# A change to a kernel

A Trainium2 kernel in Tile for eight cores. Each change is traced through the code before it is run; then its result is given, and at the end why.

## The inputs

From the reference program:

~~~python
D_MODEL = 1024
BATCH = 1
SEQ = 256
DEPTH = 1
HEAD_DIM = 64
NSA_HEADS = 8
NSA_KV_GROUPS = 2
NSA_REP = NSA_HEADS // NSA_KV_GROUPS
CMP_BLOCK = 32
CMP_STRIDE = 16
CMP_HIDDEN = 128
SLC_BLOCK = 64
SLC_TOP = 16
NSA_WINDOW = 512
NSA_QBLOCK = 64
FORCE_SCORE = 1.0e4
DIL_CONFIGS = ((128, 1), (512, 4), (2048, 16))
DIL_GROUPS = 3
DIL_HEADS_PER_GROUP = 4
DIL_HEADS = DIL_GROUPS * DIL_HEADS_PER_GROUP
DIL_QBLOCK = 128
D_FF = 2816
CONV_WIDTH = 3
RMS_EPS = 1e-6
NEG_INF = -1e30
D_IN = (NSA_HEADS * HEAD_DIM + 6 * NSA_KV_GROUPS * HEAD_DIM + 3 * NSA_HEADS
        + 3 * DIL_HEADS * HEAD_DIM + 2 * D_MODEL)
kernel_name = "hybrid_nsa_dilated_gated_merge"
_drawn_inputs = setup_float32
def setup_float32(seed: int = 0) -> dict:
    key = jax.random.key(0)
    ks = jax.random.split(key, 20)
    f = jnp.float32
    dh = HEAD_DIM
    def nrm(k, shape, scale):
        return jax.random.normal(k, shape, f) * scale
    return {
        "x": jax.random.normal(ks[0], (BATCH, SEQ, D_MODEL), f),
        "g_mix": 1.0 + nrm(ks[1], (DEPTH, D_MODEL), 0.01),
        "w_in": nrm(ks[2], (DEPTH, D_MODEL, D_IN), D_MODEL ** -0.5),
        "pe_cmp_k": nrm(ks[3], (DEPTH, CMP_BLOCK, dh), 0.1),
        "w_cmp_k1": nrm(ks[4], (DEPTH, CMP_BLOCK * dh, CMP_HIDDEN), (CMP_BLOCK * dh) ** -0.5),
        "w_cmp_k2": nrm(ks[5], (DEPTH, CMP_HIDDEN, dh), CMP_HIDDEN ** -0.5),
        "pe_cmp_v": nrm(ks[6], (DEPTH, CMP_BLOCK, dh), 0.1),
        "w_cmp_v1": nrm(ks[7], (DEPTH, CMP_BLOCK * dh, CMP_HIDDEN), (CMP_BLOCK * dh) ** -0.5),
        "w_cmp_v2": nrm(ks[8], (DEPTH, CMP_HIDDEN, dh), CMP_HIDDEN ** -0.5),
        "w_proj_nsa": nrm(ks[9], (DEPTH, NSA_HEADS * dh, D_MODEL), (NSA_HEADS * dh) ** -0.5),
        "w_proj_dil": nrm(ks[10], (DEPTH, DIL_HEADS_PER_GROUP * dh, D_MODEL), (DIL_HEADS_PER_GROUP * dh) ** -0.5),
        "w_out": nrm(ks[11], (DEPTH, D_MODEL, D_MODEL), D_MODEL ** -0.5),
        "g_ffn": 1.0 + nrm(ks[12], (DEPTH, D_MODEL), 0.01),
        "w_up": nrm(ks[13], (DEPTH, D_MODEL, 2 * D_FF), D_MODEL ** -0.5),
        "conv_w": nrm(ks[14], (DEPTH, CONV_WIDTH, D_FF), CONV_WIDTH ** -0.5),
        "conv_b": nrm(ks[15], (DEPTH, D_FF), 0.01),
        "w_down": nrm(ks[16], (DEPTH, D_FF, D_MODEL), D_FF ** -0.5),
        "g_final": 1.0 + nrm(ks[17], (D_MODEL,), 0.01),
    }
def setup_float32(seed=0):
    import zlib
    import numpy as np
    out = dict(_drawn_inputs(seed))
    spreads = {}
    factors = {'g_mix': 8.0,
     'pe_cmp_k': 8.0,
     'pe_cmp_v': 9.743,
     'g_ffn': 30.866,
     'conv_b': 41.613,
     'g_final': 33.064}
    for name, (base, spread) in spreads.items():
        noise = np.random.default_rng([zlib.crc32(name.encode()), seed]).standard_normal(out[name].shape)
        drawn = base * np.exp(spread * noise) if base else spread * noise
        out[name] = __import__('jax').numpy.asarray(drawn.astype(out[name].dtype))
    for name, factor in factors.items():
        out[name] = (out[name] * factor).astype(out[name].dtype)
    return out
def setup_inputs():
    return {k: jnp.asarray(v).astype(jnp.bfloat16) for k, v in setup_float32(0).items()}
~~~

## The kernel

This version passes the check below. Parts that the changes do not touch are left out, as marked.

~~~python
import ml_dtypes
import numpy as np
import concourse.bass as bass
from concourse import mybir
BF = mybir.dt.bfloat16
FH = mybir.dt.float16
F32 = mybir.dt.float32
ACTF = mybir.ActivationFunctionType
ALU = mybir.AluOpType
AX = mybir.AxisListType
GROUPS = [list(range(8))]
BIG = 1.0e30
EPS = 1e-6
DIL = ((128, 1), (512, 4), (2048, 16))
DBASE = 1304
def input_shard_spec():
    ax = ("core_a", "core_b", "hbm")
    return {
        "w_cmp_k1": (None, ax[1:], None),
        "w_cmp_v1": (None, ax[1:], None),
        "pe_cmp_k": (None, ax[1:], None),
        "pe_cmp_v": (None, ax[1:], None),
# ... lines 23 to 31 left out
def _tables():
# ... lines 33 to 36 left out
    md = np.zeros((2, 128, 3, 256))
# ... lines 38 to 48 left out
    tab = np.zeros((8, 128, 20), np.float32)
    dil_sl = (2.0 ** (-8.0 * np.arange(1, 13) / 12)).astype(np.float32).reshape(3, 4)
    for c in range(8):
        p = c // 2
        for i in range(2):
            tab[c, :, i] = -(2.0 ** -(2 * p + i + 1))
        for g in range(3):
            hi = np.float32(ml_dtypes.bfloat16(dil_sl[g, p]))
            tab[c, :, 2 + 2 * g] = -hi
            tab[c, :, 3 + 2 * g] = -np.float32(ml_dtypes.bfloat16(dil_sl[g, p] - hi))
        tab[c, :, 8:12] = cval
        for j in range(4):
            tab[c, 32 * j:32 * j + 32, 13 + 2 * (j % 2) + j // 2] = 0.5
# ... lines 62 to 64 left out
def kernel(tc, ins, outs):
    nc = tc.nc
    V, A, T, G, S = nc.vector, nc.scalar, nc.tensor, nc.gpsimd, nc.sync
# ... lines 68 to 73 left out
    idb_d = nc.inline_tensor(np.eye(128).astype(ml_dtypes.bfloat16), name="t_idb")
    idh_d = nc.inline_tensor(np.eye(128).astype(np.float16), name="t_idh")
    pid = S.partition_id()
    pp = pid // 2
    ss = pid % 2
    gg = pid // 4
# ... lines 80 to 86 left out
    with tc.sbuf_pool(name="sb", bufs=1) as sb, tc.psum_pool(name="ps", bufs=1) as psp:
        def st(name, shape, dt=BF):
            return sb.tile(shape, dt, name=name)
        def ps(shape, dt=F32, tag="ps", bufs=5):
            return psp.tile(shape, dt, name=tag, tag=tag, bufs=bufs)
        def ld(name, shape, src, dt=BF, eng=S):
            t = st(name, shape, dt)
            eng.dma_start(out=t[:], in_=src)
            return t
        xin = ins["x"][0].rearrange("(t p) d -> p t d", p=128)
        win = ins["w_in"][0].rearrange("(p k) c -> p k c", p=128)
        x_sb = st("x_sb", [128, 2, 1024])
        S.dma_start(out=x_sb[:, 0, :], in_=xin[:, 0, :])
        A.dma_start(out=x_sb[:, 1, :], in_=xin[:, 1, :])
        eps = st("eps", [128, 1], F32)
        V.memset(eps[:], EPS)
        dmy = st("dmy", [128, 8], F32)
        A.activation(dmy[:, 0:1], eps[:], ACTF.Exp)
        idh = ld("idh", [128, 128], idh_d[:, :], FH, A)
        gmix_b = ld("gmix_b", [128, 8], ins["g_mix"][0].rearrange("(p k) -> p k", p=128), BF, A)
        wcb = st("wcb", [128, 8, 2, 64])
        S.dma_start(out=wcb[:, :, 0, :], in_=win[:, :, bass.ds(512 + gg * 64, 64)])
        S.dma_start(out=wcb[:, :, 1, :], in_=win[:, :, bass.ds(640 + gg * 64, 64)])
        tab = ld("tab", [128, 20], tab_d[bass.ds(pid, 1), :, :].rearrange("o p c -> (o p) c"), F32)
# ... lines 111 to 124 left out
        md = st("md", [128, 3, 256])
        S.dma_start(out=md[:], in_=md_d[bass.ds(ss, 1), :, :, :].rearrange("o p g k -> (o p) g k"))
        w2 = {n: ld("w2" + n, [128, 64], ins[f"w_cmp_{n}2"][0]) for n in "kv"}
        mcmp = ld("mcmp", [128, 4, 32], mcmp_d[:, :, :])
        def after(dma, what):
            tc.add_manual_dep(dma.ins, what.ins.name, mybir.DependencyInfo(mybir.DependencyClass.Sync, mybir.DependencyReason.DATA),
                              reason="late load")
        wvg = st("wvg", [128, 8, 134])
        S.dma_start(out=wvg[:, :, 128:134], in_=win[:, :, bass.ds(1280 + pp * 6, 6)])
        wm = st("wm", [128, 8, 2, 128])
        cwr = st("cwr", [4, 352])
        wup = st("wup", [128, 8, 2, 352])
        wupi = ins["w_up"][0].rearrange("(k p) c -> p k c", p=128)
        def load_wup(h, j):
            return S.dma_start(out=wup[:, 2 * h:2 * h + 2, j, :], in_=wupi[:, 2 * h:2 * h + 2, bass.ds(2816 * j + pid * 352, 352)])
        def loads_mid(what):
            after(S.dma_start(out=wvg[:, :, 0:64], in_=win[:, :, bass.ds(896 + ss * 256 + gg * 64, 64)]), what)
            S.dma_start(out=wvg[:, :, 64:128], in_=win[:, :, bass.ds(DBASE + 2048 + pp * 64, 64)])
            for j in (1, 0):
                for h in range(2):
                    S.dma_start(out=wm[:, 4 * h:4 * h + 4, j, :], in_=win[:, 4 * h:4 * h + 4, bass.ds(3608 + 1024 * j + pid * 128, 128)])
            idb = ld("idb", [128, 128], idb_d[:, :])
            wdl = ld("wdl", [64, 4, 128], ins["w_proj_dil"][0].rearrange("(k p) c -> p k c", p=64))
            wna = ld("wna", [128, 4, 128], ins["w_proj_nsa"][0].rearrange("(k p) c -> p k c", p=128))
            gffn_b = ld("gffn_b", [128, 1], ins["g_ffn"][0].rearrange("(p o) -> p o", o=1))
            S.dma_start(out=cwr[0:3, :], in_=ins["conv_w"][0])
            S.dma_start(out=cwr[3:4, :], in_=ins["conv_b"][:, :])
            xs = ld("xs", [128, 2, 128], xin[:, :, bass.ds(pid * 128, 128)])
            wo = st("wo", [128, 8, 128])
            wo_src = ins["w_out"][0].rearrange("(k p) c -> p k c", p=128)
            for h in range(2):
                S.dma_start(out=wo[:, 4 * h:4 * h + 4, :], in_=wo_src[:, 4 * h:4 * h + 4, :])
            for j in range(2):
                load_wup(0, j)
            return idb, wdl, wna, gffn_b, xs, wo
        GC = st("GC", [128, 8, 30], F32)
        GD = st("GD", [64, 8, 256], FH)
        G1b = st("G1b", [64, 8, 128])
# ... lines 163 to 165 left out
        GS = st("GS", [128, 8, 2], F32)
        G4 = [st(f"G4_{i}", [128, 8, 256]) for i in range(2)] + [st(f"G4_{2 + t}", [96, 8, 128]) for t in range(2)]
        GF = [st(f"GF_{t}", [128, 8, 1], F32) for t in range(2)]
        G5 = [st(f"G5_{t}", [128, 8, 128]) for t in range(2)]
        every = [GC, GD, G1b, *G1, *G2, *G3, GS, *G4, *GF, *G5]
        with tc.collective(replica_groups=GROUPS, shared_outs=[e[:] for e in every], sems=len(every)) as cc:
            sems = iter(cc.sems)
            def gather(dst, payload):
                sem = next(sems)
                cc.remote_dma_broadcast_einops(dst[:], payload, remote_sem=sem, repeat="R p f -> S p R f")
                cc.wait_inc(sem, 16, acquire=[dst[:]])
            def a2a(dst, payload):
                sem = next(sems)
                cc.remote_dma_broadcast_einops(dst[:], payload, remote_sem=sem, rearrange="R P S F -> S P R F")
                cc.wait_inc(sem, 16, acquire=[dst[:]])
            def warm(n, src, w=256, tag="ps"):
                j = ps([128, 256], tag=tag, bufs=5 if tag == "ps" else 1)
                for _ in range(n):
                    T.matmul(j[:, 0:w], src[:, 0:128], src[:, 0:w], start=True, stop=True)
            E = mybir.EngineType
# ... lines 186 to 202 left out
            hdv = st("hdv", [128, 4, 32])
            ones = st("ones", [128, 128])
            onesh = st("onesh", [128, 128], FH)
            usb = st("usb", [128, 3, 258])
            z8 = st("z8", [128, 8], F32)
            junk_a = st("junk_a", [128, 2, 512])
            junk_v = st("junk_v", [128, 2, 512])
# ... lines 210 to 214 left out
            for t in range(2):
                A.activation(junk_a[:, t, :], x_sb[:, t, 0:512], ACTF.Square, scale=1.0 / 32, accum_out=sqa[:, t:t + 1])
                V.scalar_tensor_tensor(junk_v[:, t, :], x_sb[:, t, 512:1024], 1.0 / 1024, x_sb[:, t, 512:1024], ALU.mult, ALU.mult,
                                       accum_out=sqv[:, t:t + 1])
                V.scalar_tensor_tensor(sq[:, t:t + 1], sqv[:, t:t + 1], EPS, sqa[:, t:t + 1], ALU.add, ALU.add)
                G.tensor_tensor(rs1[:, t:t + 1], sq[:, t:t + 1], nhalf[:, 0:1], ALU.pow)
                if t == 0:
                    V.tensor_copy(gmix[:], gmix_b[:])
            for t in range(2):
                V.tensor_scalar(Drs[:, t, :], idh[:], rs1[:, t:t + 1], None, ALU.mult)
            G.memset(hdk[:], 0.0)
            G.memset(hdv[:], 0.0)
            G.memset(Vp[:], 0.0)
            G.memset(ones[:], 1.0 / 1024)
            G.memset(onesh[:], 1.0)
            G.memset(usb[:, :, 0:2], 0.0)
            G.memset(z8[:], 0.0)
            hT = st("hT", [128, 8, 256], FH)
            pt = [ps([128, 2, 256]) for _ in range(5)]
            where = ((0, 0), (0, 1), (1, 0), (1, 1), (2, 0), (2, 1), (3, 0), (4, 0))
            for t in range(2):
                for k in range(8):
                    T.matmul(pt[where[k][0]][:, where[k][1], t * 128:(t + 1) * 128], x_sb[:, t, k::8], Drs[:, t, :], start=True, stop=True, skip_group_check=True)
            for k in range(8):
                src = pt[where[k][0]][:, where[k][1], :]
                if k in (2, 3, 6):
                    A.activation(hT[:, k, :], src, ACTF.Copy, scale=gmix[:, k:k + 1])
                else:
                    V.tensor_scalar(hT[:, k, :], src, gmix[:, k:k + 1], None, ALU.mult)
            warm(8, wrm, tag="acc")
            pe_ps = ps([128, 8])
            T.matmul(pe_ps[:], pe_b[:], idh[0:8, 0:8], start=True, stop=True)
            pe = st("pe", [128, 8], F32)
            A.activation(pe[:], pe_ps[:], ACTF.Copy)
            def proj(out_ap, w_of_k):
                for n, k in enumerate((0, 2, 1, 3, 4, 6, 5, 7)):
                    T.matmul(out_ap, w_of_k(k), hT[:, k, :], start=(n == 0), stop=(n == 7))
            def projh(out_ap, w_of_k, t):
                for n, k in enumerate((0, 2, 1, 3, 4, 6, 5, 7)):
                    T.matmul(out_ap, w_of_k(k), hT[:, k, t * 128:(t + 1) * 128], start=(n == 0), stop=(n == 7))
            X = st("X", [128, 8, 15], FH)
            pc = ps([128, 272])
            proj(pc[:, 0:256], lambda k: wcb[:, k, :, :])
            dg = st("dg", [128, 8, 128])
            for i in range(2):
                V.tensor_scalar(dg[:, i, :], idh[:], tab[:, i:i + 1], None, ALU.mult)
            V.tensor_tensor(X[:], pc[:, bass.ds(coff_v, 240)].rearrange("p (b l) -> p l b", l=16)[:, 0:8, :],
                            pe[:].rearrange("p (l o) -> p l o", o=1).to_broadcast([128, 8, 15]), ALU.add)
            payc = st("payc", [128, 30], F32)
            payd = st("payd", [64, 2, 2, 2, 256], FH)
            def hidden():
                for kv in range(2):
                    r = slice(64 * kv, 64 * kv + 64)
                    ph = ps([128, 15])
                    for l in range(8):
                        T.matmul(ph[:], w1[r, l, :], X[r, l, :], start=(l == 0), stop=(l == 7))
                    if kv == 0:
                        A.activation(payc[:, 0:15], ph[:], ACTF.Copy)
                    else:
                        V.tensor_copy(payc[:, 15:30], ph[:])
                gather(GC, payc[:])
            def blk_mm(j):
                pb = [ps([128, 128]) for t in range(2)]
                for t in range(2):
                    projh(pb[t][:], lambda k: wblk[:, k, j * 128:(j + 1) * 128], t)
                return pb
            def blk_out(j, pb):
                last = None
                for hh in range(2):
                    r = slice(64 * hh, 64 * hh + 64)
                    s0, s1 = (pb[t][r, :].rearrange("p (o f) -> p o f", o=1).to_broadcast([64, 2, 128]) for t in range(2))
                    A.activation(payd[:, j, hh, :, 0:128], s0, ACTF.Copy, scale=tab[r, 12:13])
                    last = V.tensor_scalar(payd[:, j, hh, :, 128:256], s1, tab[r, 12:13], None, ALU.mult)
                return last
            pb = blk_mm(0)
            blk_out(0, pb)
            for i in range(2, 5):
                V.tensor_scalar(dg[:, i, :], idh[:], tab[:, i:i + 1], None, ALU.mult)
            hidden()
            pb = blk_mm(1)
            for i in range(5, 8):
                V.tensor_scalar(dg[:, i, :], idh[:], tab[:, i:i + 1], None, ALU.mult)
            gate = blk_out(1, pb)
            a2a(GD, payd[:].rearrange("p a b c f -> p (a b c) f"))
            idb, wdl, wna, gffn_b, xs, wo = loads_mid(gate)
            sps = [ps([128, 2, 128 * (t + 1)]) for t in range(2)]
            def bias(t):
                n = 128 * (t + 1)
                for i in range(2):
                    T.matmul(sps[t][:, i, :], dg[:, i, :], mc[:, 256 - n:256], start=(i == 0), stop=False, skip_group_check=True)
# ... lines 305 to 314 left out
            Q = [st(f"Q{t}", [64, 2, 128], FH) for t in range(2)]
            nm = [st(f"nm{t}", [128, 2], F32) for t in range(2)]
            P = [st(f"P{t}", [128, 2, 128 * (t + 1)], FH) for t in range(2)]
# ... lines 318 to 341 left out
                    A.activation(kcT[:], pkc[:], ACTF.Copy, scale=0.5)
            sd = ps([128, 3, 256], tag="sd", bufs=1)
            def dbias(g):
                T.matmul(sd[:, g, :], dg[:, 2 + 2 * g, :], md[:, g, :], start=(g != 1), stop=False, skip_group_check=True)
                T.matmul(sd[:, g, :], dg[:, 3 + 2 * g, :], md[:, g, :], start=False, stop=False, skip_group_check=True)
            dbias(0)
            sc = ps([128, 4, 32])
            for j in range(4):
# ... lines 350 to 364 left out
            A.activation(vc_s[:], pvc[:], ACTF.Copy)
            for g in range(3):
                T.matmul(sd[:, g, :], GD[:, g, bass.ds(ss_pe * 128, 128)], GD[:, 3 + g, :], start=False, stop=True, skip_group_check=True)
            pg = ps([128, 2, 6])
            for t in range(2):
                for k in range(8):
                    T.matmul(pg[:, t, :], hT[:, k, t * 128:(t + 1) * 128], wvg[:, k, 128:134], start=(k == 0), stop=(k == 7), skip_group_check=True)
            tg = st("tg", [128, 2, 6], F32)
            A.activation(tg[:], pg[:], ACTF.Tanh, scale=0.5)
            A.activation(sc_e[:], sc_s[:], ACTF.Exp)
            VC = st("VC", [128, 2, 2, 64])
# ... lines 376 to 379 left out
            G.tensor_scalar(gw[:], tg[:, :, bass.ds(1 + ss_g, 4)][:, :, 0:4:3], 1.0, 0.5, ALU.add, ALU.mult)
            G.tensor_scalar(gcm[:].rearrange("p i t -> p t i"), tg[:, :, 0:6:3], 1.0, None, ALU.add)
            G.tensor_tensor(gcm[:].rearrange("p i t -> p (i t)"), gcm[:].rearrange("p i t -> p (i t)"), tab[:, 8:12], ALU.mult)
            pvt = ps([128, 2, 2, 64], FH)
            for b in range(2):
                for g in range(2):
                    T.transpose(pvt[:, b, g, :], GD[:, 6 + g, b * 128:(b + 1) * 128], idh[0:64, 0:64])
            pvs = []
            for t in range(2):
                pv = ps([128, 128])
                pvs.append(pv)
                for k in range(8):
                    T.matmul(pv[:], hT[:, k, t * 128:(t + 1) * 128], wvg[:, k, 0:128], start=(k == 0), stop=(k == 7))
            nmd = st("nmd", [128, 1], F32)
            r = [st(f"r{t}", [128, 2], F32) for t in range(2)]
            V.reciprocal(r[0][:], l[0][:])
# ... lines 396 to 401 left out
            D = [st(f"D{t}", [128, 2, 128], FH) for t in range(2)]
            PT = [st(f"PT{t}", [128, 2, 128 * (t + 1)], FH) for t in range(2)]
            V.reciprocal(r[1][:], l[1][:])
            for t in range(2):
                for i in range(2):
                    V.tensor_scalar(D[t][:, i, :], idh[:], r[t][:, i:i + 1], gw[:, t, i:i + 1], ALU.mult, ALU.mult)
            lc = st("lc", [128, 4], F32)
            V.tensor_reduce(lc[:], sc_e[:], AX.X, ALU.add)
            V.reciprocal(lc[:], lc[:])
            V.reciprocal(ld_[:], ld_[:])
            Dd = st("Dd", [128, 128], FH)
            V.tensor_scalar(Dd[:], idh[:], ld_[:], None, ALU.mult)
            V.tensor_tensor(lc[:], lc[:], gcm[:].rearrange("p a b -> p (a b)"), ALU.mult)
            Pc = st("Pc", [128, 4, 32], FH)
            V.tensor_tensor(Pc[:], sc_e[:], lc[:].rearrange("p (a o) -> p a o", o=1).to_broadcast([128, 4, 32]), ALU.mult)
            sg = st("sg", [128, 2, 256], F32)
            def merge_mm(j):
                pz = ps([128, 256])
                proj(pz[:], lambda k: wm[:, k, j, :])
                return pz
            def merge_act(j, pz):
                A.activation(sg[:, j, :], pz[:], ACTF.Tanh, scale=0.5)
                G.tensor_scalar(sg[:, j, :], sg[:, j, :], 1.0, 0.5, ALU.add, ALU.mult)
            pps = {}
            def nsa_p(t):
                pps[t] = ps([128, 2, 128 * (t + 1)])
                for i in range(2):
                    for b in range(t + 1):
                        T.matmul(pps[t][:, i, b * 128:(b + 1) * 128], P[t][:, i, b * 128:(b + 1) * 128], D[t][:, i, :],
                                 start=True, stop=True, skip_group_check=True)
            O_ps = ps([128, 256], tag="acc", bufs=1)
            def nsa_pv(t, first=False):
                for i in range(2):
                    for b in range(t + 1):
                        T.matmul(O_ps[:, t * 128:(t + 1) * 128], Vp[:, b, 0, 64 - 64 * i:192 - 64 * i],
                                 PT[t][:, i, b * 128:(b + 1) * 128], start=(first and i == 0), stop=False, skip_group_check=True)
            nsa_p(0)
            nsa_p(1)
            ppd = ps([128, 3, 256], tag="sd", bufs=1)
            for g in range(3):
                for b in range(2):
                    T.matmul(ppd[:, g, b * 128:(b + 1) * 128], Pd[:, g, b * 128:(b + 1) * 128], Dd[:], start=True, stop=True,
                             skip_group_check=True)
            pz1 = merge_mm(1)
            A.activation(Vp[:, :, 1:3, 64:128], pvt[:], ACTF.Copy)
            A.activation(PT[0][:], pps[0][:], ACTF.Copy)
            A.activation(PT[1][:], pps[1][:], ACTF.Copy)
            ptc = ps([128, 128], FH)
            T.transpose(ptc[:], Pc[:].rearrange("p a b -> p (a b)"), idh[:])
            PTd = [st(f"PTd{g}", [128, 2, 128], FH) for g in range(3)]
            V.tensor_copy(PTd[0][:].rearrange("p a b -> p (a b)"), ppd[:, 0, :])
            A.activation(PTd[2][:].rearrange("p a b -> p (a b)"), ppd[:, 2, :], ACTF.Copy)
            V.tensor_copy(PTd[1][:].rearrange("p a b -> p (a b)"), ppd[:, 1, :])
            PTc = st("PTc", [128, 128], FH)
            V.tensor_copy(PTc[:], ptc[:])
            nsa_pv(0, True)
            nsa_pv(1)
            Od = ps([64, 128])
            for n, g in enumerate((0, 2, 1)):
                for b in range(2):
                    T.matmul(Od[:], Vp[:, b, 1 + g, 64:128], PTd[g][:, b, :], start=(n == 0 and b == 0), stop=(n == 2 and b == 1))
            pay1b = st("pay1b", [64, 128])
# ... lines 464 to 466 left out
                T.matmul(O_ps[:, t * 128:(t + 1) * 128], VC[:, t, :, :], PTc[:], start=False, stop=False, skip_group_check=True)
            pay1 = st("pay1", [128, 256])
            gate = V.tensor_copy(pay1[:], O_ps[:])
            for t in range(2):
                gather(G1[t], pay1[:, t * 128:(t + 1) * 128])
            merge_act(1, pz1)
            pz0 = merge_mm(0)
            merge_act(0, pz0)
            A.activation(dmy[:, 2:3], sg[:, 0, 0:1], ACTF.Gelu_apprx_tanh)
# ... lines 476 to 480 left out
            V.tensor_copy(cw[:, 0:2, :], pcw[:, 0:2, :])
            V.tensor_copy(cw[0:96, 2, :], pcw[0:96, 2, :])
            cdg = st("cdg", [128, 9, 128])
            for j in range(9):
                np_ = 128 if j < 6 else 96
                V.tensor_scalar(cdg[0:np_, j, :], idb[0:np_, :], cw[0:np_, j // 3, j % 3:j % 3 + 1], None, ALU.mult)
            warm(8, pay1)
            for h in range(1, 4):
                for j in range(2):
                    after(load_wup(h, j), gate)
            gffn = st("gffn", [128, 1], F32)
            G.tensor_copy(gffn[:], gffn_b[:])
            mb = st("mb", [128, 256], F32)
# ... lines 494 to 501 left out
            for t in range(2):
                h = slice(t * 128, t * 128 + 128)
                ya = ps([128, 128])
                for R in range(8):
                    T.matmul(ya[:], wna[:, R // 2, :], G1[t][:, R, :], start=(R == 0), stop=(R == 7))
                V.tensor_tensor(ma[:, h], ya[:], sg[:, 0, h], ALU.mult)
                V.tensor_tensor(mixed[t][:], ma[:, h], mb[:, h], ALU.add)
                gather(G2[t], mixed[t][:])
            x1p = [ps([128, 128]) for t in range(2)]
            for t in range(2):
                T.matmul(x1p[t][:], xs[:, t, :], idb[:], start=True, stop=False, skip_group_check=True)
            warm(14, mixed[0], 128)
# ... lines 514 to 546 left out
            Rb = st("Rb", [128, 256], F32)
            def wsl(i, k, j):
                if i < 2:
                    return wup[:, k, j, 0:256].rearrange("p (c two) -> p two c", two=2)[:, i, :]
                return wup[:, k, j, 256:352]
            M = (128, 128, 96)
            up, gp, cp = {}, {}, {}
            def mm3(o, i, j, ts=(0, 1)):
                for t in ts:
                    for k in range(8):
                        T.matmul(o[:M[i], t * 128:(t + 1) * 128], wsl(i, k, j), G3[t][:, k, :],
                                 start=(t == ts[0] and k == 0), stop=(t == ts[-1] and k == 7), skip_group_check=True)
            def do_u(i):
                V.tensor_tensor(usb[:M[i], i, 2:258], up[i][:M[i], :], Rb[:M[i], :], ALU.mult)
            def do_conv(i):
                cp[i] = ps([128, 256])
                m = M[i]
                for j in range(3):
                    T.matmul(cp[i][:m, :], cdg[:m, 3 * i + j, :m], usb[:m, i, j:j + 256], start=(j == 0), stop=(j == 2))
            ge = [st(f"ge{i}", [128, 256], F32) for i in range(3)]
            gr = [st(f"gr{i}", [128, 256], F32) for i in range(3)]
            act = [st(f"act{i}", [128, 256]) for i in range(3)]
            def do_gr(i, h=slice(0, 256)):
                V.tensor_tensor(gr[i][:M[i], h], gp[i][:M[i], h], Rb[:M[i], h], ALU.mult)
            def do_act(i, h=slice(0, 256)):
                m = M[i]
                A.activation(ge[i][:m, h], cp[i][:m, h], ACTF.Gelu_apprx_tanh, bias=cw[:m, i, 3:4])
                V.tensor_tensor(act[i][:m, h], gr[i][:m, h], ge[i][:m, h], ALU.mult)
            for i in range(3):
                up[i] = ps([128, 256])
                mm3(up[i], i, 0)
                if i == 0:
                    for t in range(2):
                        T.matmul(rb_ps[:, t * 128:(t + 1) * 128], onesh[:], D2[:, t, :], start=True, stop=True)
                    V.tensor_copy(Rb[:], rb_ps[:])
                do_u(i)
                if i > 0:
                    do_conv(i - 1)
                    do_act(i - 1)
                    gather(G4[i - 1], act[i - 1][:])
                gp[i] = ps([128, 256])
                if i < 2:
                    mm3(gp[i], i, 1)
                    do_gr(i)
                else:
                    gpt = [gp[i], ps([128, 256])]
                    for t in range(2):
                        h = slice(t * 128, t * 128 + 128)
                        mm3(gpt[t], i, 1, (t,))
                        if t == 0:
                            do_conv(i)
                        gp[i] = gpt[t]
                        do_gr(i, h)
                        do_act(i, h)
                        gather(G4[2 + t], act[i][:96, h])
            y = [ps([128, 128], tag="acc", bufs=1), ps([128, 128])]
            mm = []
            for t in range(2):
# ... lines 605 to 616 left out
            pay5 = st("pay5", [128, 2, 128])
            fin = st("fin", [128, 2, 1024])
            sf = st("sf", [128, 4], F32)
            j8 = st("j8", [128, 2, 8], F32)
            for t in range(2):
                A.activation(j5[:, t, :], y[t][:], ACTF.Square, scale=1.0 / 32, accum_out=pf[:, t:t + 1])
                V.tensor_tensor(pay5[:, t, :], y[t][:], gf[:], ALU.mult)
                gather(GF[t], pf[:, t:t + 1])
                gather(G5[t], pay5[:, t, :])
            for t in range(2):
                V.scalar_tensor_tensor(j8[:, t, :], GF[t][:, :, 0], EPS / 8, z8[:], ALU.add, ALU.add, accum_out=sf[:, 2 * t:2 * t + 1])
                G.tensor_tensor(sf[:, 2 * t + 1:2 * t + 2], sf[:, 2 * t:2 * t + 1], nhalf[:, 0:1], ALU.pow)
                V.tensor_scalar(fin[:, t, :].rearrange("p (r c) -> p r c", r=8), G5[t][:], sf[:, 2 * t + 1:2 * t + 2], None, ALU.mult)
                (S if t == 0 else A).dma_start(out=out[0, t * 128:(t + 1) * 128, :], in_=fin[:, t, :])
            ms.__exit__(None, None, None)
~~~

## The check

Each version is built for the chip and then run in the instruction-level simulator with its race detector on. The run must end, and the outputs must be finite and agree with the reference within bounds. A version can fail by a data race, a semaphore race, a deadlock, NaN or inf, wrong values, a read of memory that it has not written, or a refusal by the build. The simulator fills memory that was never written with NaN and refuses most reads of bytes that still belong to an earlier tile. Tile gives a tile its slot at its first write; tiles of one tag take their slots in the order in which the code first writes them, while other ready work may be reordered; a deadlock over slots is found when the kernel is built.

## Change 1, to the kernel above

~~~diff
--- before.py
+++ after.py
@@ -53,9 +53,7 @@
         for i in range(2):
             tab[c, :, i] = -(2.0 ** -(2 * p + i + 1))
         for g in range(3):
-            hi = np.float32(ml_dtypes.bfloat16(dil_sl[g, p]))
-            tab[c, :, 2 + 2 * g] = -hi
-            tab[c, :, 3 + 2 * g] = -np.float32(ml_dtypes.bfloat16(dil_sl[g, p] - hi))
+            tab[c, :, 2 + g] = -dil_sl[g, p]
         tab[c, :, 8:12] = cval
         for j in range(4):
             tab[c, 32 * j:32 * j + 32, 13 + 2 * (j % 2) + j // 2] = 0.5
@@ -138,25 +136,34 @@
         def load_wup(h, j):
             return S.dma_start(out=wup[:, 2 * h:2 * h + 2, j, :], in_=wupi[:, 2 * h:2 * h + 2, bass.ds(2816 * j + pid * 352, 352)])
         def loads_mid(what):
-            after(S.dma_start(out=wvg[:, :, 0:64], in_=win[:, :, bass.ds(896 + ss * 256 + gg * 64, 64)]), what)
-            S.dma_start(out=wvg[:, :, 64:128], in_=win[:, :, bass.ds(DBASE + 2048 + pp * 64, 64)])
+            late = []
+            def lda(t, src):
+                late.append(S.dma_start(out=t, in_=src))
+            lda(wvg[:, :, 0:64], win[:, :, bass.ds(896 + ss * 256 + gg * 64, 64)])
+            lda(wvg[:, :, 64:128], win[:, :, bass.ds(DBASE + 2048 + pp * 64, 64)])
             for j in (1, 0):
                 for h in range(2):
-                    S.dma_start(out=wm[:, 4 * h:4 * h + 4, j, :], in_=win[:, 4 * h:4 * h + 4, bass.ds(3608 + 1024 * j + pid * 128, 128)])
-            idb = ld("idb", [128, 128], idb_d[:, :])
-            wdl = ld("wdl", [64, 4, 128], ins["w_proj_dil"][0].rearrange("(k p) c -> p k c", p=64))
-            wna = ld("wna", [128, 4, 128], ins["w_proj_nsa"][0].rearrange("(k p) c -> p k c", p=128))
-            gffn_b = ld("gffn_b", [128, 1], ins["g_ffn"][0].rearrange("(p o) -> p o", o=1))
-            S.dma_start(out=cwr[0:3, :], in_=ins["conv_w"][0])
-            S.dma_start(out=cwr[3:4, :], in_=ins["conv_b"][:, :])
-            xs = ld("xs", [128, 2, 128], xin[:, :, bass.ds(pid * 128, 128)])
-            wo = st("wo", [128, 8, 128])
-            wo_src = ins["w_out"][0].rearrange("(k p) c -> p k c", p=128)
+                    lda(wm[:, 4 * h:4 * h + 4, j, :], win[:, 4 * h:4 * h + 4, bass.ds(3608 + 1024 * j + pid * 128, 128)])
+            idb = st("idb", [128, 128])
+            wdl = st("wdl", [64, 4, 128])
+            wna = st("wna", [128, 4, 128])
+            gffn_b = st("gffn_b", [128, 1])
+            lda(idb[:], idb_d[:, :])
+            lda(gffn_b[:], ins["g_ffn"][0].rearrange("(p o) -> p o", o=1))
+            lda(cwr[0:3, :], ins["conv_w"][0])
+            lda(cwr[3:4, :], ins["conv_b"][:, :])
+            lda(wdl[:], ins["w_proj_dil"][0].rearrange("(k p) c -> p k c", p=64))
+            lda(wna[:], ins["w_proj_nsa"][0].rearrange("(k p) c -> p k c", p=128))
+            for d in late:
+                after(d, what)
+            return idb, wdl, wna, gffn_b
+        xs = st("xs", [128, 2, 128])
+        wo = st("wo", [128, 8, 128])
+        wo_src = ins["w_out"][0].rearrange("(k p) c -> p k c", p=128)
+        def loads_late(what):
+            after(S.dma_start(out=xs[:], in_=xin[:, :, bass.ds(pid * 128, 128)]), what)
             for h in range(2):
-                S.dma_start(out=wo[:, 4 * h:4 * h + 4, :], in_=wo_src[:, 4 * h:4 * h + 4, :])
-            for j in range(2):
-                load_wup(0, j)
-            return idb, wdl, wna, gffn_b, xs, wo
+                after(S.dma_start(out=wo[:, 4 * h:4 * h + 4, :], in_=wo_src[:, 4 * h:4 * h + 4, :]), what)
         GC = st("GC", [128, 8, 30], F32)
         GD = st("GD", [64, 8, 256], FH)
         G1b = st("G1b", [64, 8, 128])
@@ -203,6 +210,7 @@
             hdv = st("hdv", [128, 4, 32])
             ones = st("ones", [128, 128])
             onesh = st("onesh", [128, 128], FH)
+            dg = st("dg", [128, 5, 128], FH)
             usb = st("usb", [128, 3, 258])
             z8 = st("z8", [128, 8], F32)
             junk_a = st("junk_a", [128, 2, 512])
@@ -218,46 +226,47 @@
                                        accum_out=sqv[:, t:t + 1])
                 V.scalar_tensor_tensor(sq[:, t:t + 1], sqv[:, t:t + 1], EPS, sqa[:, t:t + 1], ALU.add, ALU.add)
                 G.tensor_tensor(rs1[:, t:t + 1], sq[:, t:t + 1], nhalf[:, 0:1], ALU.pow)
+            V.tensor_copy(gmix[:], gmix_b[:])
+            for t in range(2):
+                V.tensor_scalar(Drs[:, t, :], idh[:], rs1[:, t:t + 1], None, ALU.mult)
+            hT = [st(f"hT{t}", [128, 8, 128], FH) for t in range(2)]
+            for t in range(2):
                 if t == 0:
-                    V.tensor_copy(gmix[:], gmix_b[:])
-            for t in range(2):
-                V.tensor_scalar(Drs[:, t, :], idh[:], rs1[:, t:t + 1], None, ALU.mult)
+                    pt = [ps([128, 5, 128], tag="sd", bufs=1), ps([128, 3, 128])]
+                    pk_ = [pt[0][:, k, :] for k in range(5)] + [pt[1][:, k, :] for k in range(3)]
+                    dv = [(0, 5, pt[0])]
+                else:
+                    pt = [ps([128, 4, 128]), ps([128, 3, 128]), ps([128, 1, 128], tag="acc", bufs=1)]
+                    pk_ = [pt[0][:, k, :] for k in range(4)] + [pt[2][:, 0, :]] + [pt[1][:, k, :] for k in range(3)]
+                    dv = [(0, 4, pt[0]), (4, 5, pt[2])]
+                for k in (5, 0, 1, 6, 2, 3, 7, 4):
+                    T.matmul(pk_[k], x_sb[:, t, k::8], Drs[:, t, :], start=True, stop=True, skip_group_check=True)
+                for a, b, src in dv:
+                    V.tensor_tensor(hT[t][:, a:b, :], src[:], gmix[:, a:b].rearrange("p (k o) -> p k o", o=1).to_broadcast([128, b - a, 128]), ALU.mult)
+                for k in range(5, 8):
+                    A.activation(hT[t][:, k, :], pt[1][:, k - 5, :], ACTF.Copy, scale=gmix[:, k:k + 1])
+            for i in range(5):
+                G.tensor_scalar(dg[:, i, :], idh[:], tab[:, i:i + 1], None, ALU.mult)
             G.memset(hdk[:], 0.0)
             G.memset(hdv[:], 0.0)
-            G.memset(Vp[:], 0.0)
-            G.memset(ones[:], 1.0 / 1024)
-            G.memset(onesh[:], 1.0)
+            G.memset(z8[:], 0.0)
             G.memset(usb[:, :, 0:2], 0.0)
-            G.memset(z8[:], 0.0)
-            hT = st("hT", [128, 8, 256], FH)
-            pt = [ps([128, 2, 256]) for _ in range(5)]
-            where = ((0, 0), (0, 1), (1, 0), (1, 1), (2, 0), (2, 1), (3, 0), (4, 0))
-            for t in range(2):
-                for k in range(8):
-                    T.matmul(pt[where[k][0]][:, where[k][1], t * 128:(t + 1) * 128], x_sb[:, t, k::8], Drs[:, t, :], start=True, stop=True, skip_group_check=True)
-            for k in range(8):
-                src = pt[where[k][0]][:, where[k][1], :]
-                if k in (2, 3, 6):
-                    A.activation(hT[:, k, :], src, ACTF.Copy, scale=gmix[:, k:k + 1])
-                else:
-                    V.tensor_scalar(hT[:, k, :], src, gmix[:, k:k + 1], None, ALU.mult)
-            warm(8, wrm, tag="acc")
+            warm(3, wrm, tag="acc")
             pe_ps = ps([128, 8])
             T.matmul(pe_ps[:], pe_b[:], idh[0:8, 0:8], start=True, stop=True)
             pe = st("pe", [128, 8], F32)
             A.activation(pe[:], pe_ps[:], ACTF.Copy)
             def proj(out_ap, w_of_k):
-                for n, k in enumerate((0, 2, 1, 3, 4, 6, 5, 7)):
-                    T.matmul(out_ap, w_of_k(k), hT[:, k, :], start=(n == 0), stop=(n == 7))
+                for t in range(2):
+                    for k in range(8):
+                        T.matmul(out_ap[:, t * 128:(t + 1) * 128], w_of_k(k), hT[t][:, k, :], start=(t == 0 and k == 0),
+                                 stop=(t == 1 and k == 7), skip_group_check=True)
             def projh(out_ap, w_of_k, t):
-                for n, k in enumerate((0, 2, 1, 3, 4, 6, 5, 7)):
-                    T.matmul(out_ap, w_of_k(k), hT[:, k, t * 128:(t + 1) * 128], start=(n == 0), stop=(n == 7))
+                for k in range(8):
+                    T.matmul(out_ap, w_of_k(k), hT[t][:, k, :], start=(k == 0), stop=(k == 7))
             X = st("X", [128, 8, 15], FH)
             pc = ps([128, 272])
             proj(pc[:, 0:256], lambda k: wcb[:, k, :, :])
-            dg = st("dg", [128, 8, 128])
-            for i in range(2):
-                V.tensor_scalar(dg[:, i, :], idh[:], tab[:, i:i + 1], None, ALU.mult)
             V.tensor_tensor(X[:], pc[:, bass.ds(coff_v, 240)].rearrange("p (b l) -> p l b", l=16)[:, 0:8, :],
                             pe[:].rearrange("p (l o) -> p l o", o=1).to_broadcast([128, 8, 15]), ALU.add)
             payc = st("payc", [128, 30], F32)
@@ -288,15 +297,14 @@
                 return last
             pb = blk_mm(0)
             blk_out(0, pb)
-            for i in range(2, 5):
-                V.tensor_scalar(dg[:, i, :], idh[:], tab[:, i:i + 1], None, ALU.mult)
             hidden()
             pb = blk_mm(1)
-            for i in range(5, 8):
-                V.tensor_scalar(dg[:, i, :], idh[:], tab[:, i:i + 1], None, ALU.mult)
             gate = blk_out(1, pb)
             a2a(GD, payd[:].rearrange("p a b c f -> p (a b c) f"))
-            idb, wdl, wna, gffn_b, xs, wo = loads_mid(gate)
+            idb, wdl, wna, gffn_b = loads_mid(gate)
+            G.memset(Vp[:], 0.0)
+            G.memset(ones[:], 1.0 / 1024)
+            G.memset(onesh[:], 1.0)
             sps = [ps([128, 2, 128 * (t + 1)]) for t in range(2)]
             def bias(t):
                 n = 128 * (t + 1)
@@ -342,8 +350,7 @@
                     A.activation(kcT[:], pkc[:], ACTF.Copy, scale=0.5)
             sd = ps([128, 3, 256], tag="sd", bufs=1)
             def dbias(g):
-                T.matmul(sd[:, g, :], dg[:, 2 + 2 * g, :], md[:, g, :], start=(g != 1), stop=False, skip_group_check=True)
-                T.matmul(sd[:, g, :], dg[:, 3 + 2 * g, :], md[:, g, :], start=False, stop=False, skip_group_check=True)
+                T.matmul(sd[:, g, :], dg[:, 2 + g, :], md[:, g, :], start=(g != 1), stop=False, skip_group_check=True)
             dbias(0)
             sc = ps([128, 4, 32])
             for j in range(4):
@@ -365,10 +372,15 @@
             A.activation(vc_s[:], pvc[:], ACTF.Copy)
             for g in range(3):
                 T.matmul(sd[:, g, :], GD[:, g, bass.ds(ss_pe * 128, 128)], GD[:, 3 + g, :], start=False, stop=True, skip_group_check=True)
+            pvt = ps([128, 2, 2, 64], FH)
+            for b in range(2):
+                for g in range(2):
+                    T.transpose(pvt[:, b, g, :], GD[:, 6 + g, b * 128:(b + 1) * 128], idh[0:64, 0:64])
+            A.activation(Vp[:, :, 1:3, 64:128], pvt[:], ACTF.Copy)
             pg = ps([128, 2, 6])
             for t in range(2):
                 for k in range(8):
-                    T.matmul(pg[:, t, :], hT[:, k, t * 128:(t + 1) * 128], wvg[:, k, 128:134], start=(k == 0), stop=(k == 7), skip_group_check=True)
+                    T.matmul(pg[:, t, :], hT[t][:, k, :], wvg[:, k, 128:134], start=(k == 0), stop=(k == 7), skip_group_check=True)
             tg = st("tg", [128, 2, 6], F32)
             A.activation(tg[:], pg[:], ACTF.Tanh, scale=0.5)
             A.activation(sc_e[:], sc_s[:], ACTF.Exp)
@@ -380,16 +392,12 @@
             G.tensor_scalar(gw[:], tg[:, :, bass.ds(1 + ss_g, 4)][:, :, 0:4:3], 1.0, 0.5, ALU.add, ALU.mult)
             G.tensor_scalar(gcm[:].rearrange("p i t -> p t i"), tg[:, :, 0:6:3], 1.0, None, ALU.add)
             G.tensor_tensor(gcm[:].rearrange("p i t -> p (i t)"), gcm[:].rearrange("p i t -> p (i t)"), tab[:, 8:12], ALU.mult)
-            pvt = ps([128, 2, 2, 64], FH)
-            for b in range(2):
-                for g in range(2):
-                    T.transpose(pvt[:, b, g, :], GD[:, 6 + g, b * 128:(b + 1) * 128], idh[0:64, 0:64])
             pvs = []
             for t in range(2):
                 pv = ps([128, 128])
                 pvs.append(pv)
                 for k in range(8):
-                    T.matmul(pv[:], hT[:, k, t * 128:(t + 1) * 128], wvg[:, k, 0:128], start=(k == 0), stop=(k == 7))
+                    T.matmul(pv[:], hT[t][:, k, :], wvg[:, k, 0:128], start=(k == 0), stop=(k == 7))
             nmd = st("nmd", [128, 1], F32)
             r = [st(f"r{t}", [128, 2], F32) for t in range(2)]
             V.reciprocal(r[0][:], l[0][:])
@@ -405,12 +413,12 @@
             for t in range(2):
                 for i in range(2):
                     V.tensor_scalar(D[t][:, i, :], idh[:], r[t][:, i:i + 1], gw[:, t, i:i + 1], ALU.mult, ALU.mult)
+            V.reciprocal(ld_[:], ld_[:])
+            Dd = st("Dd", [128, 128], FH)
+            V.tensor_scalar(Dd[:], idh[:], ld_[:], None, ALU.mult)
             lc = st("lc", [128, 4], F32)
             V.tensor_reduce(lc[:], sc_e[:], AX.X, ALU.add)
             V.reciprocal(lc[:], lc[:])
-            V.reciprocal(ld_[:], ld_[:])
-            Dd = st("Dd", [128, 128], FH)
-            V.tensor_scalar(Dd[:], idh[:], ld_[:], None, ALU.mult)
             V.tensor_tensor(lc[:], lc[:], gcm[:].rearrange("p a b -> p (a b)"), ALU.mult)
             Pc = st("Pc", [128, 4, 32], FH)
             V.tensor_tensor(Pc[:], sc_e[:], lc[:].rearrange("p (a o) -> p a o", o=1).to_broadcast([128, 4, 32]), ALU.mult)
@@ -437,27 +445,25 @@
                                  PT[t][:, i, b * 128:(b + 1) * 128], start=(first and i == 0), stop=False, skip_group_check=True)
             nsa_p(0)
             nsa_p(1)
-            ppd = ps([128, 3, 256], tag="sd", bufs=1)
+            ppd = [ps([128, 2, 256]), ps([128, 1, 256])]
             for g in range(3):
                 for b in range(2):
-                    T.matmul(ppd[:, g, b * 128:(b + 1) * 128], Pd[:, g, b * 128:(b + 1) * 128], Dd[:], start=True, stop=True,
+                    T.matmul(ppd[g // 2][:, g % 2, b * 128:(b + 1) * 128], Pd[:, g, b * 128:(b + 1) * 128], Dd[:], start=True, stop=True,
                              skip_group_check=True)
-            pz1 = merge_mm(1)
-            A.activation(Vp[:, :, 1:3, 64:128], pvt[:], ACTF.Copy)
             A.activation(PT[0][:], pps[0][:], ACTF.Copy)
             A.activation(PT[1][:], pps[1][:], ACTF.Copy)
             ptc = ps([128, 128], FH)
             T.transpose(ptc[:], Pc[:].rearrange("p a b -> p (a b)"), idh[:])
             PTd = [st(f"PTd{g}", [128, 2, 128], FH) for g in range(3)]
-            V.tensor_copy(PTd[0][:].rearrange("p a b -> p (a b)"), ppd[:, 0, :])
-            A.activation(PTd[2][:].rearrange("p a b -> p (a b)"), ppd[:, 2, :], ACTF.Copy)
-            V.tensor_copy(PTd[1][:].rearrange("p a b -> p (a b)"), ppd[:, 1, :])
+            for g in range(2):
+                V.tensor_copy(PTd[g][:].rearrange("p a b -> p (a b)"), ppd[0][:, g, :])
+            A.activation(PTd[2][:].rearrange("p a b -> p (a b)"), ppd[1][:, 0, :], ACTF.Copy)
             PTc = st("PTc", [128, 128], FH)
             V.tensor_copy(PTc[:], ptc[:])
             nsa_pv(0, True)
             nsa_pv(1)
             Od = ps([64, 128])
-            for n, g in enumerate((0, 2, 1)):
+            for n, g in enumerate((0, 1, 2)):
                 for b in range(2):
                     T.matmul(Od[:], Vp[:, b, 1 + g, 64:128], PTd[g][:, b, :], start=(n == 0 and b == 0), stop=(n == 2 and b == 1))
             pay1b = st("pay1b", [64, 128])
@@ -467,8 +473,10 @@
                 T.matmul(O_ps[:, t * 128:(t + 1) * 128], VC[:, t, :, :], PTc[:], start=False, stop=False, skip_group_check=True)
             pay1 = st("pay1", [128, 256])
             gate = V.tensor_copy(pay1[:], O_ps[:])
+            loads_late(gate)
             for t in range(2):
                 gather(G1[t], pay1[:, t * 128:(t + 1) * 128])
+            pz1 = merge_mm(1)
             merge_act(1, pz1)
             pz0 = merge_mm(0)
             merge_act(0, pz0)
@@ -481,13 +489,11 @@
             V.tensor_copy(cw[:, 0:2, :], pcw[:, 0:2, :])
             V.tensor_copy(cw[0:96, 2, :], pcw[0:96, 2, :])
             cdg = st("cdg", [128, 9, 128])
-            for j in range(9):
-                np_ = 128 if j < 6 else 96
-                V.tensor_scalar(cdg[0:np_, j, :], idb[0:np_, :], cw[0:np_, j // 3, j % 3:j % 3 + 1], None, ALU.mult)
-            warm(8, pay1)
-            for h in range(1, 4):
-                for j in range(2):
-                    after(load_wup(h, j), gate)
+            for j in range(6, 9):
+                V.tensor_scalar(cdg[0:96, j, :], idb[0:96, :], cw[0:96, 2, j % 3:j % 3 + 1], None, ALU.mult)
+            warm(4, pay1)
+            for h in range(2):
+                after(load_wup(h, 0), gate)
             gffn = st("gffn", [128, 1], F32)
             G.tensor_copy(gffn[:], gffn_b[:])
             mb = st("mb", [128, 256], F32)
@@ -505,8 +511,10 @@
                 for R in range(8):
                     T.matmul(ya[:], wna[:, R // 2, :], G1[t][:, R, :], start=(R == 0), stop=(R == 7))
                 V.tensor_tensor(ma[:, h], ya[:], sg[:, 0, h], ALU.mult)
-                V.tensor_tensor(mixed[t][:], ma[:, h], mb[:, h], ALU.add)
+                gate2 = V.tensor_tensor(mixed[t][:], ma[:, h], mb[:, h], ALU.add)
                 gather(G2[t], mixed[t][:])
+            for h, j in ((2, 0), (3, 0), (0, 1), (1, 1), (2, 1), (3, 1)):
+                after(load_wup(h, j), gate2)
             x1p = [ps([128, 128]) for t in range(2)]
             for t in range(2):
                 T.matmul(x1p[t][:], xs[:, t, :], idb[:], start=True, stop=False, skip_group_check=True)
@@ -551,11 +559,11 @@
                 return wup[:, k, j, 256:352]
             M = (128, 128, 96)
             up, gp, cp = {}, {}, {}
-            def mm3(o, i, j, ts=(0, 1)):
+            def mm3(o, i, j, ts=(0, 1), own=False):
                 for t in ts:
                     for k in range(8):
                         T.matmul(o[:M[i], t * 128:(t + 1) * 128], wsl(i, k, j), G3[t][:, k, :],
-                                 start=(t == ts[0] and k == 0), stop=(t == ts[-1] and k == 7), skip_group_check=True)
+                                 start=((own or t == 0) and k == 0), stop=((own or t == 1) and k == 7), skip_group_check=True)
             def do_u(i):
                 V.tensor_tensor(usb[:M[i], i, 2:258], up[i][:M[i], :], Rb[:M[i], :], ALU.mult)
             def do_conv(i):
@@ -572,33 +580,48 @@
                 m = M[i]
                 A.activation(ge[i][:m, h], cp[i][:m, h], ACTF.Gelu_apprx_tanh, bias=cw[:m, i, 3:4])
                 V.tensor_tensor(act[i][:m, h], gr[i][:m, h], ge[i][:m, h], ALU.mult)
-            for i in range(3):
+            cv = [st(f"cv{i}", [128, 256], F32) for i in range(2)]
+            def conv_v(i):
+                A.activation(cv[i][:], usb[:, i, 0:256], ACTF.Identity, bias=cw[:, i, 3:4], scale=cw[:, i, 0:1])
+                for j in (1, 2):
+                    V.scalar_tensor_tensor(cv[i][:], usb[:, i, j:j + 256], cw[:, i, j:j + 1], cv[i][:], ALU.mult, ALU.add)
+                A.activation(ge[i][:], cv[i][:], ACTF.Gelu_apprx_tanh)
+            def act_v(i):
+                do_gr(i)
+                V.tensor_tensor(act[i][:], gr[i][:], ge[i][:], ALU.mult)
+                gather(G4[i], act[i][:])
+            for i in range(2):
                 up[i] = ps([128, 256])
-                mm3(up[i], i, 0)
+                gp[i] = ps([128, 256])
                 if i == 0:
+                    mm3(up[0], 0, 0, (0,))
+                    mm3(gp[0], 0, 1, (0,))
+                    mm3(up[0], 0, 0, (1,))
                     for t in range(2):
                         T.matmul(rb_ps[:, t * 128:(t + 1) * 128], onesh[:], D2[:, t, :], start=True, stop=True)
                     V.tensor_copy(Rb[:], rb_ps[:])
+                    mm3(gp[0], 0, 1, (1,))
+                else:
+                    mm3(up[1], 1, 0)
+                    mm3(gp[1], 1, 1)
                 do_u(i)
-                if i > 0:
-                    do_conv(i - 1)
-                    do_act(i - 1)
-                    gather(G4[i - 1], act[i - 1][:])
-                gp[i] = ps([128, 256])
-                if i < 2:
-                    mm3(gp[i], i, 1)
-                    do_gr(i)
-                else:
-                    gpt = [gp[i], ps([128, 256])]
-                    for t in range(2):
-                        h = slice(t * 128, t * 128 + 128)
-                        mm3(gpt[t], i, 1, (t,))
-                        if t == 0:
-                            do_conv(i)
-                        gp[i] = gpt[t]
-                        do_gr(i, h)
-                        do_act(i, h)
-                        gather(G4[2 + t], act[i][:96, h])
+                conv_v(i)
+                act_v(i)
+            i = 2
+            up[i] = ps([128, 256])
+            mm3(up[i], i, 0)
+            do_u(i)
+            gpt = [ps([128, 256]) for t in range(2)]
+            for t in range(2):
+                h = slice(t * 128, t * 128 + 128)
+                mm3(gpt[t], i, 1, (t,), own=True)
+                if t == 0:
+                    do_conv(i)
+                gp[i] = gpt[t]
+                do_gr(i, h)
+                do_act(i, h)
+                gather(G4[2 + t], act[i][:96, h])
+            A.activation(dmy[0:96, 4:5], ge[2][0:96, 255:256], ACTF.Sqrt, scale=0.0, bias=eps[0:96, :])
             y = [ps([128, 128], tag="acc", bufs=1), ps([128, 128])]
             mm = []
             for t in range(2):
@@ -617,6 +640,7 @@
             pay5 = st("pay5", [128, 2, 128])
             fin = st("fin", [128, 2, 1024])
             sf = st("sf", [128, 4], F32)
+            sr = st("sr", [128, 2], F32)
             j8 = st("j8", [128, 2, 8], F32)
             for t in range(2):
                 A.activation(j5[:, t, :], y[t][:], ACTF.Square, scale=1.0 / 32, accum_out=pf[:, t:t + 1])
@@ -625,7 +649,12 @@
                 gather(G5[t], pay5[:, t, :])
             for t in range(2):
                 V.scalar_tensor_tensor(j8[:, t, :], GF[t][:, :, 0], EPS / 8, z8[:], ALU.add, ALU.add, accum_out=sf[:, 2 * t:2 * t + 1])
-                G.tensor_tensor(sf[:, 2 * t + 1:2 * t + 2], sf[:, 2 * t:2 * t + 1], nhalf[:, 0:1], ALU.pow)
-                V.tensor_scalar(fin[:, t, :].rearrange("p (r c) -> p r c", r=8), G5[t][:], sf[:, 2 * t + 1:2 * t + 2], None, ALU.mult)
+                A.activation(sf[:, 2 * t + 1:2 * t + 2], sf[:, 2 * t:2 * t + 1], ACTF.Sqrt)
+                if t == 0:
+                    V.reciprocal(sr[:, 0:1], sf[:, 1:2])
+            for t in range(2):
+                if t == 1:
+                    V.reciprocal(sr[:, 1:2], sf[:, 3:4])
+                V.tensor_scalar(fin[:, t, :].rearrange("p (r c) -> p r c", r=8), G5[t][:], sr[:, t:t + 1], None, ALU.mult)
                 (S if t == 0 else A).dma_start(out=out[0, t * 128:(t + 1) * 128, :], in_=fin[:, t, :])
             ms.__exit__(None, None, None)
~~~

### Trace

1. The hunks, in order.
 - `_tables`: `tab` columns 2..4 hold one slope each.
 - `loads_mid`: every late DMA gets an edge to `what`; `xs` and `wo` move to `loads_late`.
 - `dg`: [128,5,128] in FH, built on GpSimd.
 - `hT`: two tiles. `pt` uses tags sd, ps and acc. `proj` and `projh` follow.
 - The memsets of `Vp`, `ones` and `onesh` move behind the a2a.
 - `dbias`: one matmul per g.
 - `pvt` and its copy move up; the `Dd` lines move ahead of `lc`.
 - `ppd`: two ps tiles. `pz1` moves later; `Od` runs g = 0, 1, 2.
 - `cdg`: indices 6..8 only. `wup` loads are gated by `gate` and `gate2`.
 - `mm3` gains `own`. Conv for i<2 moves to ACT and DVE (`cv`).
 - The final pow becomes Sqrt plus reciprocal (`sr`).

2. PSUM footprint. ps is 5 banks and acc is 1. sd is [128,3,256] F32 = 3072 B, padded to 2 banks. The total is 8.
 - New `pt[0]` at t=0 is 5*128*4 = 2560 B, within the same 2 banks. k=3 ends at byte 2048 and k=4 starts there, so no matmul crosses a bank.
 - At t=1, `[128,4,128]` is exactly 2048 B, and `pt[2]` is 512 B in acc.
 - `ppd[0]` is 2048 B.
 All fit.

3. Transposes into `hT`. Each matmul is a lone `start=True, stop=True`. The Trainium skill's PSUM page says `first_mm` clears bits and not data, so earlier columns of the bank survive.
 - t=0: DVE reads k 0..4 from the sd tile, ACT reads k 5..7 from `pt[1]`.
 - t=1: `dv` covers 0..4 from `pt[0]`, then `pt[2]`, matching `pk_` (four, acc, three).
 All 8 rows of both `hT[t]` are written. The multiply has one PSUM and one SBUF input, which is legal.

4. Can those slots deadlock? The ps tiles are written in the order t=0 `pt[1]`, t=1 `pt[1]` (k=5 is first), t=1 `pt[0]`, then `pe_ps` and `pc`: five. The next tiles need only the ACT and DVE evacuations above. acc goes `pt[2]`, `warm(3, ...)`, later `O_ps`; `pt[2]` is freed by its `hT` multiply. sd goes `pt[0]`, then `sd`. No release waits on a later tile.

5. `proj` by halves. At t=0, k=0 start clears the bank's bits. At t=1, k=0 has start False and meets clear bits in columns 128..255, so it overwrites; k=1..7 accumulate. Does anything else start in that bank in between? The 16 matmuls are adjacent on PE, and each `proj` output has its own tile. The sums are complete.

6. `dg` in FH against BF `md`: is mixing legal? `proj` already multiplies BF `wcb` by FH `hT`. Fp16 slopes have about 2^-12 relative error. At a bias of size b the score error is about b*2^-12, while the weight falls as e^-b, so the effect is negligible. The smallest slopes, 2^-8, are normal fp16 numbers. Columns are 2+g = 2, 3, 4 in both `tab` and `dg`; `tab[:, 8:12]` and 12 keep their places. The mask entries of `md` are in lines left out; their product with one slope keeps the sign of the former `-hi` term.

7. `dbias` flags. g=0 and g=1 share bank 0 (1024 B each), and g=2 has bank 1. g=0 starts and clears; g=1 does not start and overwrites onto clear bits; g=2 starts. The later GD matmuls accumulate onto set bits. Calls for g=1 and g=2 lie in lines left out; the flag pattern they rely on is unchanged.

8. Moved memsets. Does anything read `Vp`, `ones` or `onesh` before the new place? The lines from the old place through `a2a(GD, ...)` are `hT`, `pe`, X, `hidden` and `blk`; none names them. `Vp` is next written by the copy of `pvt`, which follows the memset in trace order, and Tile orders the overlap. `usb[:, :, 0:2]` and `z8` keep their memsets.

9. Late loads. Who fills each tile? idb, gffn_b, cwr, wdl, wna, wvg (columns 0..127) and wm are filled in `loads_mid`; xs and wo in `loads_late(gate)`. The `wup` pairs are (0,0), (1,0), then (2,0), (3,0), (0,1), (1,1), (2,1), (3,1): all eight.
 Could an S-queue wait form a cycle? `gate` (the pay1 copy) needs only earlier loads. `gate2` needs `G1`, `wna` and `sg`; `sg` needs `wm`, gated by the earlier `blk_out`. None needs `xs`, `wo` or `wup`.

10. Attention slots. Order: pv0, pv1, pps0, pps1, ppd0 fill five. ppd1 waits for pv0 and ptc for pv1, whose evacuations (lines left out) feed `Vp`, needed only afterwards. `Od` waits for pps0, released by `PT[0]`. The `pz1` write now follows, and `merge_act(1, pz1)` still precedes the `mb` lines. The ppd index g//2, g%2 gives (0,0), (0,1), (1,0), the same that the copies read.

11. The up phase. PE order: up0 t=0, gp0 t=0, up0 t=1, rb, gp0 t=1. up0 t=1 has start False, since `own` is false and t=1, and overwrites in its own bank after the t=0 start. `stop` falls at t=1, k=7. gp0 is alike in another bank. For i=2, `own=True` lets each `gpt[t]` start its own tile; columns h alone are read.
 Slots: up0, gp0 and perhaps `rb_ps` are three. up1 and gp1 make five, and up2 waits for the first of them to be released, by the `Rb` copy or by `do_u(0)`; both need matmuls that PE has already passed. If two older tiles were still held, up1 would wait on the same release. No cycle.

12. Conv on DVE. `cv` = usb[0:256]*cw0 + cw3, then j=1 and j=2 are added in place at equal addresses. That is the three-tap sum with bias that `cdg` gave, and Gelu then has no bias. `cdg` is read only by `do_conv(2)`, at indices 6..8 and partitions 0..95, all written. `cw[:, 0:2, :]` is written on all 128 partitions. `gr` is written in `do_gr` before `act_v` multiplies.

13. The tail. The dummy Sqrt computes sqrt(0*ge + eps) on 96 partitions of `ge[2]`, written by `do_act`. The final step takes sqrt(sum + EPS) and then the DVE reciprocal, which replaces pow -0.5; the ScalarE page recommends reciprocal and Sqrt over Rsqrt. DVE order stt0, reciprocal 0, stt1, reciprocal 1 needs only Sqrt 0 and Sqrt 1 in ACT order. `sr[:, t]` is written before each use.

14. SBUF growth: cv 2048 B less 768 B from `dg`, plus 8 B; small. `dg` on GpSimd uses SBUF operands only.

15. Weighing. No step leaves a fault. The riskiest new access is the split `mm3` on up0 and gp0, closed by `start=((own or t == 0) and k == 0)`. The ps slot order around the hidden evacuations is the remaining uncertainty. The forecast is a pass.

Verdict before the run: it passes the check (chance of passing: 83 in 100).

### Result

The version passed the check.

## Why change 1 passed

A near version was refused by the build:

~~~text
ValueError: I-525 (InstTensorCopy): ins[0], tensor 'ps_520', is in PSUM, which the Pool engine (nc.gpsimd) cannot read or write, and the compiler refuses it. Issue this instruction on nc.vector or nc.scalar, or give it a tensor in SBUF
~~~

From that version to this one:

~~~diff
--- before.py
+++ after.py
@@ -373,4 +373,9 @@
             for g in range(3):
                 T.matmul(sd[:, g, :], GD[:, g, bass.ds(ss_pe * 128, 128)], GD[:, 3 + g, :], start=False, stop=True, skip_group_check=True)
+            pvt = ps([128, 2, 2, 64], FH)
+            for b in range(2):
+                for g in range(2):
+                    T.transpose(pvt[:, b, g, :], GD[:, 6 + g, b * 128:(b + 1) * 128], idh[0:64, 0:64])
+            A.activation(Vp[:, :, 1:3, 64:128], pvt[:], ACTF.Copy)
             pg = ps([128, 2, 6])
             for t in range(2):
@@ -388,9 +393,4 @@
             G.tensor_scalar(gcm[:].rearrange("p i t -> p t i"), tg[:, :, 0:6:3], 1.0, None, ALU.add)
             G.tensor_tensor(gcm[:].rearrange("p i t -> p (i t)"), gcm[:].rearrange("p i t -> p (i t)"), tab[:, 8:12], ALU.mult)
-            pvt = ps([128, 2, 2, 64], FH)
-            for b in range(2):
-                for g in range(2):
-                    T.transpose(pvt[:, b, g, :], GD[:, 6 + g, b * 128:(b + 1) * 128], idh[0:64, 0:64])
-            G.tensor_copy(Vp[:, :, 1:3, 64:128], pvt[:])
             pvs = []
             for t in range(2):
~~~

The place where the near version broke is the evacuation of `pvt`, the transposed values, into `Vp`. `pvt = ps([128, 2, 2, 64], FH)` is a PSUM tile, and the whole block moves up, directly behind the `sd` matmuls. What keeps it right is `A.activation(Vp[:, :, 1:3, 64:128], pvt[:], ACTF.Copy)`: ScalarE reads PSUM and writes SBUF.

The near version had the block in its old place and issued `G.tensor_copy(Vp[:, :, 1:3, 64:128], pvt[:])` there. Its message names an `InstTensorCopy`, I-525, whose `ins[0]`, tensor `ps_520`, "is in PSUM, which the Pool engine (nc.gpsimd) cannot read or write". That instruction is this copy: it is the only GpSimd instruction in the differing lines, it reads a tile of tag `ps`, and the version without it builds. The deciding rule stands in the message, and the Trainium skill's PSUM page says the same: GpSimd cannot touch PSUM.

The two versions differ only in the copy's instruction and engine and in the block's position. The move is sound too: the memset `G.memset(Vp[:], 0.0)` is issued earlier, and Tile orders the overlapping writes to `Vp`. The other new GpSimd work, `G.tensor_scalar(dg[:, i, :], idh[:], tab[:, i:i + 1], None, ALU.mult)`, has SBUF operands only. Behaviour on a chip was not run.

The trace in hindsight. The outcome was right, but the deciding line was only brushed: step 1 lists the move of `pvt` and its copy, step 8 orders that copy behind the memset, and step 14 checks GpSimd operands for `dg` alone. No step asks which engine reads `pvt`. Recounts hold: 5 + 1 + 2 = 8 PSUM banks, 2560 B, and 2048 − 768 + 8 = 1288 B of growth. Step 5's adjacency on PE is not needed for its conclusion; its separate tile closes it. Steps 6, 7, 10 and 11 lean on left-out lines (the `md` entries, the later `dbias` calls, the `pv` evacuations, `rb_ps`). The pass settles the slot-order doubt of steps 10 and 11 for this build.

To carry over. When a PSUM evacuation is moved or given to another engine, check the engine of that copy against the memory of each operand: GpSimd may not read or write PSUM, while ScalarE and VectorE may.
